# A change to a kernel

A Trainium2 kernel in Tile for eight cores. Each change is traced through the code before it is run; then its result is given, and at the end why.

## The inputs

From the reference program:

~~~python
D_MODEL = 1024
BATCH = 1
SEQ = 2048
DEPTH = 1
MIX_WIDTH = D_MODEL
GLA_HEADS = 4
GLA_DK = 64
GLA_DV = 128
GLA_QK = GLA_HEADS * GLA_DK
GLA_V = GLA_HEADS * GLA_DV
GLA_GATE_RANK = 16
GLA_GATE_NORM = 16.0
HGRN_HEADS = 4
HGRN_DF = 128
HGRN_DV = 128
HGRN_F = HGRN_HEADS * HGRN_DF
HGRN_V = HGRN_HEADS * HGRN_DV
D_FF = 4 * D_MODEL
CHUNK = 64
EPS = 1e-6
IN_SPLITS = (GLA_QK, GLA_QK, GLA_V, GLA_V, GLA_GATE_RANK, HGRN_F, HGRN_F, HGRN_V, HGRN_V)
IN_COLS = sum(IN_SPLITS)
kernel_name = "hybrid_gla_hgrn2_sandwich_block"
_drawn_inputs = setup_float32
def setup_float32(seed: int = 0) -> dict:
    key = jax.random.key(0)
    ks = jax.random.split(key, 16)
    f32 = jnp.float32
    def nrm(k, shape, fan_in):
        return jax.random.normal(k, shape, f32) * (fan_in ** -0.5)
    def gain(k, shape):
        return 1.0 + 0.02 * jax.random.normal(k, shape, f32)
    return {
        "x": jax.random.normal(ks[0], (BATCH, SEQ, D_MODEL), f32),
        "w_in": nrm(ks[1], (DEPTH, D_MODEL, IN_COLS), D_MODEL),
        "w_gk_up": nrm(ks[2], (DEPTH, GLA_GATE_RANK, GLA_QK), GLA_GATE_RANK),
        "b_gk": 0.02 * jax.random.normal(ks[3], (DEPTH, GLA_QK), f32),
        "gla_norm_w": gain(ks[4], (DEPTH, GLA_V)),
        "hgrn_norm_w": gain(ks[5], (DEPTH, HGRN_V)),
        "hgrn_lower_bounds": 0.01 * jax.random.normal(ks[6], (DEPTH + 1, HGRN_F), f32),
        "w_out": nrm(ks[7], (DEPTH, MIX_WIDTH, D_MODEL), MIX_WIDTH),
        "pre_mix_norm": gain(ks[8], (DEPTH, D_MODEL)),
        "post_mix_norm": gain(ks[9], (DEPTH, D_MODEL)),
        "pre_mlp_norm": gain(ks[10], (DEPTH, D_MODEL)),
        "post_mlp_norm": gain(ks[11], (DEPTH, D_MODEL)),
        "w_up": nrm(ks[12], (DEPTH, D_MODEL, D_FF), D_MODEL),
        "w_down": nrm(ks[13], (DEPTH, D_FF, D_MODEL), D_FF),
    }
def setup_float32(seed=0):
    import zlib
    import numpy as np
    out = dict(_drawn_inputs(seed))
    spreads = {}
    factors = {'b_gk': 8.0,
     'gla_norm_w': 74.749,
     'hgrn_norm_w': 70.787,
     'hgrn_lower_bounds': 56.634,
     'post_mix_norm': 10.173,
     'pre_mlp_norm': 41.018,
     'post_mlp_norm': 58.079}
    for name, (base, spread) in spreads.items():
        noise = np.random.default_rng([zlib.crc32(name.encode()), seed]).standard_normal(out[name].shape)
        drawn = base * np.exp(spread * noise) if base else spread * noise
        out[name] = __import__('jax').numpy.asarray(drawn.astype(out[name].dtype))
    for name, factor in factors.items():
        out[name] = (out[name] * factor).astype(out[name].dtype)
    return out
def setup_inputs():
    return {k: jnp.asarray(v).astype(jnp.bfloat16) for k, v in setup_float32(0).items()}
~~~

## The kernel

This version passes the check below. Lines that stand in the diff are not repeated here, as marked.

~~~python
import numpy as np
import concourse.bass as bass
from concourse import mybir
from concourse.replica_groups import get_cc_xor_peer_info
BF = mybir.dt.bfloat16
F32 = mybir.dt.float32
U16 = mybir.dt.uint16
AF = mybir.ActivationFunctionType
OP = mybir.AluOpType
EPS = 1e-6
GROUPS = [list(range(8))]
GMIN = -10.0
FMIN = float(np.exp(GMIN))
def input_shard_spec():
    return {"x": (None, ("core_a", "core_b", "hbm"), None)}
def kernel(tc, ins, outs):
    nc = tc.nc
    out = outs[0]
    w_in, w_out, w_up, w_dn = ins["w_in"][0], ins["w_out"][0], ins["w_up"][0], ins["w_down"][0]
    act, dve, pe, pool, sp = nc.scalar, nc.vector, nc.tensor, nc.gpsimd, nc.sync
    ENG = mybir.EngineType
# ... lines 22 to 36 stand in the diff
        xv = ins["x"][0].rearrange("(a p) d -> a p d", p=128)
        for a in range(2):
            sp.dma_start(out=xt[a][:], in_=xv[a])
        ident = sb.tile([128, 128], BF, name="ident")
        act.dma_start(out=ident[:], in_=ident_d[:, :])
# ... lines 42 to 50 stand in the diff
            st = n // splits
            for s in range(splits):
                sp.dma_start(out=t[:, :, s * st:(s + 1) * st],
# ... lines 54 to 82 stand in the diff
            sp.dma_start(out=t[:], in_=w_up[:, i * 512:(i + 1) * 512].rearrange("(k p) c -> p k c", p=128))
            wu.append(t)
        wd = []
        for i in range(8):
# ... lines 87 to 127 stand in the diff
        dve.tensor_tensor(out=sm[:, 1, :], in0=l0, in1=sm[:, 0, :], op=OP.subtract)
        dve.tensor_tensor(out=sm[:, 2, :], in0=l1, in1=sm[:, 0, :], op=OP.subtract)
        act.activation(sm[:, 3:5, :], sm[:, 1:3, :], AF.Exp)
        dve.tensor_tensor(out=sm[:, 5, :], in0=sm[:, 3, :], in1=sm[:, 4, :], op=OP.add)
        dve.reciprocal(sm[:, 5, :], sm[:, 5, :])
        lb = sb.tile([128, 3, 4], F32, name="lb")
        dve.tensor_tensor(out=sm[:, 6, :], in0=sm[:, 3, :], in1=sm[:, 5, :], op=OP.mult)
# ... lines 135 to 179 stand in the diff
            act.activation(ua[:, j, :], pu[:, j, :], AF.Abs, bias=vT[:, 24 + j:25 + j])
# ... lines 181 to 221 stand in the diff
                            pe.matmul(pst[q * 64:(q + 1) * 64, i, :], lhsT=ktok[:, t, a, q * 64:(q + 1) * 64],
# ... lines 223 to 276 stand in the diff
                o0 = c * 128
                s = 2 * c
                pe.matmul(p[:, s, :], lhsT=kg[pr, t, o0:o0 + 128], rhs=qd[pr, t, o0:o0 + 128], start=True, stop=True)
                for l in (32, 64, 128):
                    hl = l // 2
                    for m in range(128 // l):
                        b0 = m * l
# ... lines 284 to 300 stand in the diff
        lw = sb.tile([128, 7, 6], F32, name="lw")
        dve.tensor_copy(out=lw[:, 6, :], in_=bm[:, 7, :])
        for r in range(5, -1, -1):
# ... lines 304 to 328 stand in the diff
                v0 = vt[:, 0, h * 128:(h + 1) * 128]
                v1 = vt[:, 1, h * 128:(h + 1) * 128]
# ... lines 331 to 392 stand in the diff
            for hh in range(2):
# ... lines 394 to 407 stand in the diff
            for a in range(2):
                for arm in tc.SwitchCoreId([ENG.Pool], n=128):
                    r = arm.logical % 8
                    if r == 0:
                        cc.wait_entry_barrier(synchronizes=[])
                        tot = sum(bin(get_cc_xor_peer_info(arm.logical + q, q, node_id_4=arm.node_id_4).peer_dma_mask).count("1") for q in range(1, 8))
                        cc.wait_inc(cc.sems[a], tot, acquire=[stage[a][:]])
                    else:
                        peer = get_cc_xor_peer_info(arm.logical, r, node_id_4=arm.node_id_4)
                        cc.remote_dma(stage[a][:, r - 1, :], ys[a][:], remote_sem=cc.sems[a], pid=peer.peer_pid,
                                      routing_id=peer.peer_routing_id, dma_engine_mask=peer.peer_dma_mask)
                sp.dma_start(out=ov[a, :, 0:1, :], in_=ys[a][:].unsqueeze(1))
                sp.dma_start(out=ov[a, :, 1:8, :], in_=stage[a][:])
~~~

## The check

Each version is built for the chip and then run in the instruction-level simulator with its race detector on. The run must end, and the outputs must be finite and agree with the reference within bounds. A version can fail by a data race, a semaphore race, a deadlock, NaN or inf, wrong values, a read of memory that it has not written, or a refusal by the build. The simulator fills memory that was never written with NaN and refuses most reads of bytes that still belong to an earlier tile. Tile gives a tile its slot at its first write; tiles of one tag take their slots in the order in which the code first writes them, while other ready work may be reordered; a deadlock over slots is found when the kernel is built. The race detector takes semaphore waits and drains, with what follows from them, as order. Queue order serves between TensorE's matmuls and transposes, except in the row-tile case below; on another engine it does not order a compute instruction's write after an earlier compute instruction's read, whatever the distance. It also counts as data races, when nothing orders them, two engines on one PSUM bank and 32-partition quadrant, reads included; two matmuls from different row tiles of one tiling mode into one bank and quadrant; and two Pool instructions in which different Q7 cores both read or both write the same 16 partitions, the cores being counted from each operand's start partition. A wait on an engine's compute instruction covers its earlier compute instructions. Most reads of SBUF or PSUM bytes last written under another tensor's name are refused, padding included.

## Change 1, to the kernel above

~~~diff
--- before.py
+++ after.py
@@ -22,15 +22,16 @@
     import ml_dtypes
     bf = ml_dtypes.bfloat16
     ident_np = np.eye(128, dtype=np.float32).astype(bf)
-    mask_np = np.triu(np.ones((128, 128), np.uint16))
+    mask_np = np.stack([np.triu(np.ones((128, 128), np.uint16)), np.ones((128, 128), np.uint16), np.triu(np.ones((128, 128), np.uint16))], axis=1)
     rank_np = np.zeros((8, 128, 8), np.float32)
     for c in range(8):
         rank_np[c, :, :c] = 1.0
     ident_d = nc.inline_tensor(ident_np, name="c_ident")
     mask_d = nc.inline_tensor(mask_np, name="c_mask")
     rank_d = nc.inline_tensor(rank_np, name="c_rank")
-    with tc.sbuf_pool(name="sb", bufs=1) as sb, tc.sbuf_pool(name="wp", bufs=9) as wp, \
-            tc.sbuf_pool(name="tmp", bufs=2) as tp, tc.psum_pool(name="ps", bufs=4) as ps:
+    with tc.sbuf_pool(name="sb", bufs=1) as sb, tc.sbuf_pool(name="wp", bufs=8) as wp, \
+            tc.sbuf_pool(name="tmp", bufs=2) as tp, tc.psum_pool(name="ps", bufs=4) as ps, \
+            tc.manual_schedule(engines={ENG.PE, ENG.Activation, ENG.DVE, ENG.Pool}):
         act.preload_act_table_set("natural_log_exp_and_others")
         pid = sp.partition_id()
         xt = [sb.tile([128, 1024], BF, name=f"xt{a}", tag=f"xt{a}") for a in range(2)]
@@ -42,9 +43,9 @@
         vr = sb.tile([34, 128], BF, name="vr")
         r0 = 0
         for nm, n in (("pre_mix_norm", 8), ("pre_mlp_norm", 8), ("gla_norm_w", 4), ("hgrn_norm_w", 4), ("b_gk", 2)):
-            act.dma_start(out=vr[r0:r0 + n, :], in_=ins[nm][0].rearrange("(k p) -> k p", p=128))
+            (act if r0 == 0 else pool).dma_start(out=vr[r0:r0 + n, :], in_=ins[nm][0].rearrange("(k p) -> k p", p=128))
             r0 += n
-        act.dma_start(out=vr[26:34, :], in_=ins["hgrn_lower_bounds"].rearrange("l (k p) -> (l k) p", p=128))
+        pool.dma_start(out=vr[26:34, :], in_=ins["hgrn_lower_bounds"].rearrange("l (k p) -> (l k) p", p=128))
         wtiles = {}
         def wload(name, c0, n, splits=1):
             t = wp.tile([128, 8, 512], BF, name="w", tag="w")
@@ -54,29 +55,29 @@
                              in_=w_in[:, c0 + s * st:c0 + (s + 1) * st].rearrange("(k p) c -> p k c", p=128))
             wtiles[name] = t
         wload("hf", 2064, 512, 2)
+        wload("hq", 1552, 512, 2)
         wglr = sb.tile([128, 8, 16], BF, name="wglr")
         sp.dma_start(out=wglr[:], in_=w_in[:, 1536:1552].rearrange("(k p) c -> p k c", p=128))
         wgk = sb.tile([16, 256], BF, name="wgk")
         sp.dma_start(out=wgk[:], in_=ins["w_gk_up"][0])
-        wload("qk", 0, 512, 2)
+        wload("qk", 0, 512)
         wload("gv", 512, 512)
         wload("hi", 2576, 512)
-        wload("hq", 1552, 512)
         wload("gg", 1024, 512)
         wload("hg", 3088, 512)
-        maskt = sb.tile([128, 128], U16, name="maskt")
-        sp.dma_start(out=maskt[:], in_=mask_d[:, :])
+        maskt = sb.tile([128, 3, 128], U16, name="maskt")
+        sp.dma_start(out=maskt[:], in_=mask_d[:, :, :])
         mrank = sb.tile([128, 8], F32, name="mrank")
         sp.dma_start(out=mrank[:], in_=rank_d[bass.ds(pid, 1)].rearrange("o p r -> (o p) r"))
-        pmx = sb.tile([128, 1024], BF, name="pmx")
-        sp.dma_start(out=pmx[:], in_=ins["post_mix_norm"][0:1, :].to_broadcast([128, 1024]))
-        pml = sb.tile([128, 1024], BF, name="pml")
-        sp.dma_start(out=pml[:], in_=ins["post_mlp_norm"][0:1, :].to_broadcast([128, 1024]))
         wo = []
         for i in range(2):
             t = wp.tile([128, 4, 1024], BF, name="w", tag="w")
             sp.dma_start(out=t[:], in_=w_out[i * 512:(i + 1) * 512, :].rearrange("(k p) c -> p k c", p=128))
             wo.append(t)
+        pmx = sb.tile([128, 1024], BF, name="pmx")
+        sp.dma_start(out=pmx[:], in_=ins["post_mix_norm"][0:1, :].to_broadcast([128, 1024]))
+        pml = sb.tile([128, 1024], BF, name="pml")
+        sp.dma_start(out=pml[:], in_=ins["post_mlp_norm"][0:1, :].to_broadcast([128, 1024]))
         wu = []
         for i in range(8):
             t = wp.tile([128, 8, 512], BF, name="w", tag="w")
@@ -87,41 +88,45 @@
             t = wp.tile([128, 4, 1024], BF, name="w", tag="w")
             sp.dma_start(out=t[:], in_=w_dn[i * 512:(i + 1) * 512, :].rearrange("(k p) c -> p k c", p=128))
             wd.append(t)
-        ones = sb.tile([128, 128], BF, name="ones")
-        dve.memset(ones[:], 1.0 / 128.0)
-        def rstd_of(ss, n):
-            l = tp.tile([128, 1], F32, name="lnv", tag="lnv")
-            act.activation(l[:], ss[:], AF.Ln, bias=epsb[:], scale=1.0 / n)
-            r = tp.tile([128, 1], F32, name="rst", tag="rst")
-            act.activation(r[:], l[:], AF.Exp, scale=-0.5)
-            return r
         epsb = sb.tile([128, 1], F32, name="epsb")
         dve.memset(epsb[:], EPS)
         oneb = sb.tile([128, 1], F32, name="oneb")
         dve.memset(oneb[:], 1.0)
-        vps = ps.tile([128, 34], BF, name="vps", tag="z")
+        ones = sb.tile([128, 128], BF, name="ones")
+        dve.memset(ones[:], 1.0 / 128.0)
+        zero = sb.tile([128, 256], F32, name="zero")
+        dve.memset(zero[:], 0.0)
+        sc_all = sb.tile([128, 8, 3, 128], BF, name="sc_all")
+        pool.memset(sc_all[:].bitcast(F32), 0.0)
+        s0 = sb.tile([128, 8, 128], BF, name="s0")
+        pool.memset(s0[:, 0:4, :].bitcast(F32), 0.0)
+        ssx = sb.tile([128, 2], F32, name="ssx")
+        rx = sb.tile([128, 2], F32, name="rx")
+        jk = tp.tile([128, 1024], BF, name="jk", tag="f2k", bufs=6)
+        act.activation(jk[:], xt[0][:], AF.Square, accum_out=ssx[:, 0:1])
+        jk = tp.tile([128, 1024], BF, name="jk", tag="f2k", bufs=6)
+        dve.scalar_tensor_tensor(out=jk[:], in0=xt[1][:], scalar=1.0, in1=xt[1][:], op0=OP.mult, op1=OP.mult, accum_out=ssx[:, 1:2])
+        act.activation(rx[:], ssx[:], AF.Ln, bias=epsb[:], scale=1.0 / 1024)
+        act.activation(rx[:], rx[:], AF.Exp, scale=-0.5)
+        vps = ps.tile([128, 34], BF, name="vps", tag="s", bufs=2)
         pe.transpose(vps[:], vr[:], ident[0:34, 0:34])
         vT = sb.tile([128, 34], F32, name="vT")
         dve.tensor_copy(out=vT[:], in_=vps[:])
-        def transpose_in(src, dst, col0, a):
-            pt = ps.tile([128, 8, 128], BF, name="pt", tag="z")
-            for k in range(8):
-                pe.transpose(pt[:, k, :], src[:, k * 128:(k + 1) * 128], ident[:])
+        xnT = sb.tile([128, 8, 256], BF, name="xnT", tag="xnT")
+        xps = {}
+        for a in range(2):
+            dg = tp.tile([128, 128], BF, name="dg", tag="dg")
+            dve.tensor_scalar(out=dg[:], in0=ident[:], scalar1=rx[:, a:a + 1], scalar2=None, op0=OP.mult)
             for hh in range(2):
-                dve.tensor_tensor(out=dst[:, hh * 4:hh * 4 + 4, :], in0=pt[:, hh * 4:hh * 4 + 4, :],
-                                  in1=vT[:, col0 + hh * 4:col0 + hh * 4 + 4].unsqueeze(2).to_broadcast([128, 4, 128]), op=OP.mult)
-        xnT = sb.tile([128, 8, 256], BF, name="xnT", tag="xnT")
-        for a in range(2):
-            ss = tp.tile([128, 1], F32, name="ss", tag="ss")
-            jk = tp.tile([128, 1024], BF, name="jk", tag="f2k", bufs=6)
-            if a == 0:
-                act.activation(jk[:], xt[a][:], AF.Square, accum_out=ss[:])
-            else:
-                dve.scalar_tensor_tensor(out=jk[:], in0=xt[a][:], scalar=1.0, in1=xt[a][:], op0=OP.mult, op1=OP.mult, accum_out=ss[:])
-            r = rstd_of(ss, 1024)
-            xn = tp.tile([128, 1024], BF, name="xn", tag="f2k", bufs=6)
-            dve.tensor_scalar(out=xn[:], in0=xt[a][:], scalar1=r[:], scalar2=None, op0=OP.mult)
-            transpose_in(xn, xnT[:, :, a * 128:(a + 1) * 128], 0, a)
+                p = ps.tile([128, 4, 128], F32, name="xp", tag="z")
+                for k in range(4):
+                    pe.matmul(p[:, k, :], lhsT=xt[a][:, (hh * 4 + k) * 128:(hh * 4 + k + 1) * 128], rhs=dg[:], start=True, stop=True)
+                xps[a, hh] = p
+        for a, hh in ((0, 0), (1, 0), (1, 1)):
+            dve.tensor_tensor(out=xnT[:, hh * 4:hh * 4 + 4, a * 128:(a + 1) * 128], in0=xps[a, hh][:],
+                              in1=vT[:, hh * 4:hh * 4 + 4].unsqueeze(2).to_broadcast([128, 4, 128]), op=OP.mult)
+        for k in range(4):
+            act.activation(xnT[:, 4 + k, 0:128], xps[0, 1][:, k, :], AF.Copy, scale=vT[:, 4 + k:5 + k])
         l0, l1 = vT[:, 26:30], vT[:, 30:34]
         sm = sb.tile([128, 8, 4], F32, name="sm")
         dve.tensor_tensor(out=sm[:, 0, :], in0=l0, in1=l1, op=OP.max)
@@ -135,45 +140,48 @@
         dve.tensor_scalar(out=lb[:, 0, :], in0=sm[:, 6, :], scalar1=FMIN, scalar2=None, op0=OP.max)
         dve.tensor_scalar(out=lb[:, 1, :], in0=sm[:, 6, :], scalar1=-1.0, scalar2=1.0, op0=OP.mult, op1=OP.add)
         dve.tensor_scalar(out=lb[:, 2, :], in0=sm[:, 6, :], scalar1=1.0, scalar2=-1.0, op0=OP.mult, op1=OP.add)
-        def zpair(wt, c0, start_ps=None):
+        act.preload_act_table_set("sigmoid_and_others")
+        def zpair(wt, c0):
             p = ps.tile([128, 2, 256], F32, name="zp", tag="z")
             for j in range(2):
                 for k in range(8):
                     pe.matmul(p[:, j, :], lhsT=wt[:, k, c0 + j * 128:c0 + (j + 1) * 128], rhs=xnT[:, k, :], start=(k == 0), stop=(k == 7))
             return p
-        def sigmoid_of(p):
-            e = tp.tile([128, 2, 256], F32, name="sge", tag="f2k", bufs=6)
-            act.activation(e[:], p[:], AF.Exp, scale=-1.0)
-            dve.tensor_scalar(out=e[:], in0=e[:], scalar1=1.0, scalar2=None, op0=OP.add)
-            s = tp.tile([128, 2, 256], F32, name="sgs", tag="f2k", bufs=6)
-            dve.reciprocal(s[:], e[:])
-            return s
         bT = sb.tile([128, 6, 256], F32, name="bT", tag="bT")
         kT = sb.tile([128, 6, 256], BF, name="kT")
         qT = sb.tile([128, 6, 256], BF, name="qT")
-        gT = sb.tile([128, 6, 256], F32, name="gT", tag="T6")
-        zero = sb.tile([128, 256], F32, name="zero")
-        dve.memset(zero[:], 0.0)
-        def scan(t):
-            dve.tensor_tensor_scan(out=bT[:, t, :], data0=gT[:, t, :], data1=zero[:], initial=0.0, op0=OP.add, op1=OP.add)
+        gT = sb.tile([128, 6, 256], F32, name="gT", tag="S1")
+        sgf = []
         for pr in range(2):
             p = zpair(wtiles["hf"], pr * 256)
-            s = sigmoid_of(p)
+            s = tp.tile([128, 2, 256], F32, name="sgf", tag="f2k", bufs=6)
+            act.activation(s[:], p[:], AF.Sigmoid)
+            sgf.append(s)
             for j in range(2):
                 h = pr * 2 + j
-                act.activation(gT[:, 2 + h, :], s[:, j, :], AF.Ln, bias=lb[:, 0, h:h + 1], scale=lb[:, 1, h:h + 1])
-                scan(2 + h)
                 dve.tensor_scalar(out=kT[:, 2 + h, :], in0=s[:, j, :], scalar1=lb[:, 2, h:h + 1], scalar2=lb[:, 1, h:h + 1], op0=OP.mult, op1=OP.add)
-        pg = ps.tile([16, 256], F32, name="pg", tag="z")
+        for pr in range(2):
+            p = zpair(wtiles["hq"], pr * 256)
+            s = tp.tile([128, 2, 256], F32, name="sgq", tag="f2k", bufs=6)
+            act.activation(s[:], p[:], AF.Sigmoid)
+            dve.tensor_tensor(out=qT[:, 2 + pr * 2:4 + pr * 2, :], in0=p[:], in1=s[:], op=OP.mult)
+        act.preload_act_table_set("natural_log_exp_and_others")
+        pg = ps.tile([16, 256], F32, name="pg", tag="s", bufs=2)
         for k in range(8):
             pe.matmul(pg[:], lhsT=wglr[:, k, :], rhs=xnT[:, k, :], start=(k == 0), stop=(k == 7))
         glrT = sb.tile([16, 256], BF, name="glrT")
         dve.tensor_copy(out=glrT[:], in_=pg[:])
         pk = zpair(wtiles["qk"], 256)
-        act.copy(kT[:, 0:2, :], pk[:])
-        pu = ps.tile([128, 2, 256], F32, name="pu", tag="z")
+        pu = ps.tile([128, 2, 256], F32, name="pu", tag="s", bufs=2)
         for j in range(2):
             pe.matmul(pu[:, j, :], lhsT=wgk[:, j * 128:(j + 1) * 128], rhs=glrT[:], start=True, stop=True)
+        def scan(t):
+            dve.tensor_tensor_scan(out=bT[:, t, :], data0=gT[:, t, :], data1=zero[:], initial=0.0, op0=OP.add, op1=OP.add)
+        for h in range(4):
+            act.activation(gT[:, 2 + h, :], sgf[h // 2][:, h % 2, :], AF.Ln, bias=lb[:, 0, h:h + 1], scale=lb[:, 1, h:h + 1])
+            scan(2 + h)
+        exb = sb.tile([128, 6], F32, name="exb")
+        dve.tensor_copy(out=exb[:, 2:6], in_=bT[:, 2:6, 255])
         ua = sb.tile([128, 2, 256], F32, name="ua", tag="ua")
         um = sb.tile([128, 2, 256], F32, name="um", tag="um")
         for j in range(2):
@@ -181,41 +189,92 @@
             dve.tensor_scalar(out=um[:, j, :], in0=pu[:, j, :], scalar1=vT[:, 24 + j:25 + j], scalar2=0.0, op0=OP.add, op1=OP.min)
         act.activation(ua[:], ua[:], AF.Exp, scale=-1.0)
         act.activation(ua[:], ua[:], AF.Ln, bias=oneb[:])
+        dve.tensor_copy(out=kT[:, 0:2, :], in_=pk[:])
         dve.tensor_tensor(out=um[:], in0=um[:], in1=ua[:], op=OP.subtract)
         dve.tensor_scalar(out=gT[:, 0:2, :], in0=um[:], scalar1=1.0 / 16.0, scalar2=GMIN, op0=OP.mult, op1=OP.max)
         for j in range(2):
             scan(j)
+        dve.tensor_copy(out=exb[:, 0:2], in_=bT[:, 0:2, 255])
+        kd = sb.tile([128, 6, 256], BF, name="kd")
+        def kdecay(ts):
+            for t in ts:
+                act.activation(kd[:, t, :], bT[:, t, :], AF.Exp, bias=exb[:, t:t + 1], scale=-1.0)
+                dve.tensor_tensor(out=kd[:, t, :], in0=kd[:, t, :], in1=kT[:, t, :], op=OP.mult)
+        kdecay((2, 3, 4, 5))
         vt = sb.tile([128, 2, 1024], BF, name="vt")
-        for gi, nm in enumerate(("gv", "hi")):
+        def values(gi, nm, eng):
             for a in range(2):
                 p = ps.tile([128, 512], F32, name="vp", tag="z")
                 for k in range(8):
                     pe.matmul(p[:], lhsT=xnT[:, k, a * 128:(a + 1) * 128], rhs=wtiles[nm][:, k, :], start=(k == 0), stop=(k == 7))
-                act.copy(vt[:, a, gi * 512:(gi + 1) * 512], p[:])
+                if eng is act:
+                    act.copy(vt[:, a, gi * 512:(gi + 1) * 512], p[:])
+                else:
+                    dve.tensor_copy(out=vt[:, a, gi * 512:(gi + 1) * 512], in_=p[:])
+        xlt = sb.tile([128, 4, 6, 256], BF, name="xlt", tag="xlt")
+        dq = sb.tile([128, 3, 6, 256], BF, name="dq", tag="S0")
+        qd, kg, qg = dq[:, 0], dq[:, 1], dq[:, 2]
+        LV = (256, 128, 64, 32)
+        xl = {l: xlt[:, li] for li, l in enumerate(LV)}
+        HG, GL = slice(2, 6), slice(0, 2)
+        fl = lambda ap: ap.rearrange("p t i -> p (t i)")
+        def relative(ts, l, eng):
+            n = ts.stop - ts.start
+            d = tp.tile([128, 1024], F32, name="rel", tag="rel", bufs=3)
+            bv = bT[:, ts, :].rearrange("p t (n l) -> p (t n) l", l=l)
+            dv = d[:, 0:n * 256].rearrange("p (m l) -> p m l", l=l)
+            m = n * 256 // l
+            if l == 16:
+                eng.tensor_tensor(out=dv, in0=bv, in1=bv[:, :, 7:8].to_broadcast([128, m, l]), op=OP.subtract)
+            else:
+                hl = l // 2
+                ref = bv[:, :, hl - 1:hl].to_broadcast([128, m, hl])
+                eng.tensor_tensor(out=dv[:, :, 0:hl], in0=ref, in1=bv[:, :, 0:hl], op=OP.subtract)
+                eng.tensor_tensor(out=dv[:, :, hl:], in0=bv[:, :, hl:], in1=ref, op=OP.subtract)
+            return d[:, 0:n * 256]
+        def level(ts, l, d):
+            n = ts.stop - ts.start
+            e = tp.tile([128, 1024], BF, name="ee", tag="ee", bufs=3)
+            act.activation(e[:, 0:n * 256], d, AF.Exp)
+            ev = e[:, 0:n * 256].rearrange("p (m l) -> p m l", l=l)
+            hl = l // 2
+            xvw = xl[l][:, ts, :].rearrange("p t (n l) -> p (t n) l", l=l)
+            kv = kT[:, ts, :].rearrange("p t (n l) -> p (t n) l", l=l)
+            qv = qT[:, ts, :].rearrange("p t (n l) -> p (t n) l", l=l)
+            dve.tensor_tensor(out=xvw[:, :, 0:hl], in0=kv[:, :, 0:hl], in1=ev[:, :, 0:hl], op=OP.mult)
+            dve.tensor_tensor(out=xvw[:, :, hl:], in0=qv[:, :, hl:], in1=ev[:, :, hl:], op=OP.mult)
+        def scaled(ts, dst, srcm, arg, scl):
+            n = ts.stop - ts.start
+            e = tp.tile([128, 1024], BF, name="ee", tag="ee", bufs=3)
+            act.activation(e[:, 0:n * 256], arg, AF.Exp, scale=scl)
+            dve.tensor_tensor(out=fl(dst[:, ts, :]), in0=fl(srcm[:, ts, :]), in1=e[:, 0:n * 256], op=OP.mult)
+        values(0, "gv", act)
+        d = relative(HG, 16, pool)
+        scaled(HG, kg, kT, d, -1.0)
+        scaled(HG, qd, qT, d, 1.0)
+        kdecay((0, 1))
+        for l in (32, 64):
+            level(HG, l, relative(HG, l, pool))
+        values(1, "hi", dve)
         ex = sb.tile([128, 780], BF, name="ex")
-        exb = sb.tile([128, 6], F32, name="exb")
-        dve.tensor_copy(out=exb[:], in_=bT[:, :, 255])
         dve.tensor_copy(out=ex[:, 768:774], in_=exb[:])
         dve.tensor_tensor(out=ex[:, 774:780], in0=exb[:], in1=ex[:, 768:774], op=OP.subtract)
-        kd = sb.tile([128, 6, 256], BF, name="kd")
         ktok = sb.tile([128, 6, 2, 128], BF, name="ktok")
-        for t in (2, 3, 4, 5, 0, 1):
-            act.activation(kd[:, t, :], bT[:, t, :], AF.Exp, bias=exb[:, t:t + 1], scale=-1.0)
-            dve.tensor_tensor(out=kd[:, t, :], in0=kd[:, t, :], in1=kT[:, t, :], op=OP.mult)
         for pr in (1, 2, 0):
-            pt = ps.tile([128, 2, 2, 128], BF, name="ptk", tag="z")
+            pt = ps.tile([128, 2, 2, 128], BF, name="ptk", tag="o", bufs=2)
             for j in range(2):
                 for a in range(2):
                     pe.transpose(pt[:, j, a, :], kd[:, pr * 2 + j, a * 128:(a + 1) * 128], ident[:])
             dve.tensor_copy(out=ktok[:, pr * 2:pr * 2 + 2], in_=pt[:])
+        pqz = zpair(wtiles["qk"], 0)
         for g0, gts in ((2, (2, 3, 4, 5)), (0, (0, 1))):
-            pst = ps.tile([128, 4, 128], F32, name="pst", tag="z")
+            pst = ps.tile([128, 4, 128], F32, name="pst", tag="s", bufs=2)
             for i, t in enumerate(gts):
-                for a in range(2):
-                    if t >= 2:
-                        h = t + 2
+                if t >= 2:
+                    h = t + 2
+                    for a in range(2):
                         pe.matmul(pst[:, i, :], lhsT=ktok[:, t, a, :], rhs=vt[:, a, h * 128:(h + 1) * 128], start=(a == 0), stop=(a == 1))
-                if t < 2:
+                else:
                     for q in range(2):
                         for a in range(2):
                             h = 2 * t + q
@@ -223,54 +282,25 @@
                                       rhs=vt[:, a, h * 128:(h + 1) * 128], start=(a == 0), stop=(a == 1))
             n = len(gts)
             dve.tensor_copy(out=ex[:, g0 * 128:(g0 + n) * 128].rearrange("p (t v) -> p t v", v=128), in_=pst[:, 0:n, :])
+        dve.tensor_scalar(out=qT[:, 0:2, :], in0=pqz[:], scalar1=0.125, scalar2=None, op0=OP.mult)
+        for l in (128, 256):
+            level(HG, l, relative(HG, l, pool))
+        relg = {}
+        for l in (16, 32):
+            relg[l] = relative(GL, l, pool)
         exall = sb.tile([128, 8, 780], BF, name="exall", tag="S1")
         with tc.collective(replica_groups=GROUPS, shared_outs=[exall[:]], sems=1) as cc:
             inc = cc.remote_dma_broadcast_einops(exall[:], ex[:], remote_sem=cc.sems[0], repeat="R p f -> S p R f")
             cc.wait_inc(cc.sems[0], inc, acquire=[exall[:]])
-        sc_all = sb.tile([128, 8, 3, 128], BF, name="sc_all", tag="T6")
-        pool.memset(sc_all[:].bitcast(F32), 0.0)
-        p = zpair(wtiles["qk"], 0)
-        act.activation(qT[:, 0:2, :], p[:], AF.Copy, scale=0.125)
+        scaled(HG, qg, qT, fl(bT[:, HG, :]), 1.0)
+        gz = {}
         for pr in range(2):
-            p = zpair(wtiles["hq"], pr * 256)
-            s = sigmoid_of(p)
-            dve.tensor_tensor(out=qT[:, 2 + pr * 2:4 + pr * 2, :], in0=p[:], in1=s[:], op=OP.mult)
-        def rel(ts, n, l, ref, eng):
-            d = tp.tile([128, 768], F32, name="rel", tag="rel")
-            bv = bT[:, ts, :].rearrange("p t (n l) -> p (t n) l", l=l)
-            dv = d[:].rearrange("p (m l) -> p m l", l=l)
-            eng.tensor_tensor(out=dv, in0=bv, in1=bv[:, :, ref:ref + 1].to_broadcast([128, 3 * n, l]), op=OP.subtract)
-            return d, dv
-        xl = {}
-        xlt = sb.tile([128, 4, 6, 256], BF, name="xlt", tag="xlt")
-        dq = sb.tile([128, 3, 6, 256], BF, name="dq", tag="S0")
-        qd, kg, qg = dq[:, 0], dq[:, 1], dq[:, 2]
-        for li, l in enumerate((256, 128, 64, 32)):
-            xl[l] = xlt[:, li]
-        for gi, ts in enumerate((slice(3, 6), slice(0, 3))):
-            for li, l in enumerate((256, 128, 64, 32)):
-                n = 256 // l
-                d, dv = rel(ts, n, l, l // 2 - 1, dve if l in (256, 64) else pool)
-                e = tp.tile([128, 768], BF, name="ee", tag="ee")
-                ev = e[:].rearrange("p (m l) -> p m l", l=l)
-                act.activation(ev[:, :, 0:l // 2], dv[:, :, 0:l // 2], AF.Exp, scale=-1.0)
-                act.activation(ev[:, :, l // 2:], dv[:, :, l // 2:], AF.Exp)
-                xvw = xl[l][:, ts, :].rearrange("p t (n l) -> p (t n) l", l=l)
-                kv = kT[:, ts, :].rearrange("p t (n l) -> p (t n) l", l=l)
-                qv = qT[:, ts, :].rearrange("p t (n l) -> p (t n) l", l=l)
-                dve.tensor_tensor(out=xvw[:, :, 0:l // 2], in0=kv[:, :, 0:l // 2], in1=ev[:, :, 0:l // 2], op=OP.mult)
-                dve.tensor_tensor(out=xvw[:, :, l // 2:], in0=qv[:, :, l // 2:], in1=ev[:, :, l // 2:], op=OP.mult)
-            d, _ = rel(ts, 16, 16, 7, dve)
-            fl = lambda ap: ap.rearrange("p t i -> p (t i)")
-            for dst, srcm, argap, scl in ((qd, qT, d[:], 1.0), (kg, kT, d[:], -1.0), (qg, qT, fl(bT[:, ts, :]), 1.0)):
-                e = tp.tile([128, 768], BF, name="ee", tag="ee")
-                act.activation(e[:], argap, AF.Exp, scale=scl)
-                dve.tensor_tensor(out=fl(dst[:, ts, :]), in0=fl(srcm[:, ts, :]), in1=e[:], op=OP.mult)
+            gz["gg", pr] = zpair(wtiles["gg"], pr * 256)
         def hslice(h):
             if h < 4:
                 return h // 2, slice(64 * (h % 2), 64 * (h % 2) + 64)
             return h - 2, slice(0, 128)
-        for h in (4, 5, 6, 7, 0, 1, 2, 3):
+        def scores(h):
             t, pr = hslice(h)
             p = ps.tile([128, 3, 128], F32, name="scp", tag="s", bufs=2)
             for c in range(2):
@@ -284,17 +314,29 @@
                         pe.matmul(p[b0:b0 + hl, s, b0 + hl:b0 + l], lhsT=xl[l][pr, t, o0 + b0:o0 + b0 + hl],
                                   rhs=xl[l][pr, t, o0 + b0 + hl:o0 + b0 + l], start=True, stop=True)
             pe.matmul(p[:, 1, :], lhsT=xl[256][pr, t, 0:128], rhs=xl[256][pr, t, 128:256], start=True, stop=True)
-            act.copy(sc_all[:, h, 1, :], p[:, 1, :])
-            for s in (0, 2):
-                dve.copy_predicated(sc_all[:, h, s, :], maskt[:], p[:, s, :])
+            dve.copy_predicated(sc_all[:, h], maskt[:], p[:])
+        scores(4)
+        scaled(GL, kg, kT, relg[16], -1.0)
+        scaled(GL, qd, qT, relg[16], 1.0)
+        scores(5)
+        level(GL, 32, relg[32])
+        level(GL, 64, relative(GL, 64, dve))
+        scores(6)
+        level(GL, 128, relative(GL, 128, dve))
+        level(GL, 256, relative(GL, 256, dve))
+        scores(7)
+        scaled(GL, qg, qT, fl(bT[:, GL, :]), 1.0)
+        for pr in range(2):
+            gz["hg", pr] = zpair(wtiles["hg"], pr * 256)
+        act.preload_act_table_set("silu_and_others")
         sg = sb.tile([128, 8, 256], BF, name="sg", tag="sgt")
         for gi, nm in enumerate(("gg", "hg")):
             for pr in range(2):
-                p = zpair(wtiles[nm], pr * 256)
-                s = sigmoid_of(p)
-                for j in range(2):
-                    h = gi * 4 + pr * 2 + j
-                    dve.scalar_tensor_tensor(out=sg[:, h, :], in0=p[:, j, :], scalar=vT[:, 16 + h:17 + h], in1=s[:, j, :], op0=OP.mult, op1=OP.mult)
+                h = gi * 4 + pr * 2
+                act.activation(sg[:, h:h + 2, :], gz[nm, pr][:], AF.Silu)
+        act.preload_act_table_set("natural_log_exp_and_others")
+        for h in range(4):
+            scores(h)
         bm = sb.tile([128, 8, 6], F32, name="bm")
         dve.tensor_tensor(out=bm[:], in0=exall[:, :, 768:774], in1=exall[:, :, 774:780], op=OP.add)
         dve.tensor_tensor(out=bm[:], in0=bm[:], in1=mrank[:].unsqueeze(2).to_broadcast([128, 8, 6]), op=OP.mult)
@@ -304,25 +346,24 @@
             dve.tensor_tensor(out=lw[:, r, :], in0=lw[:, r + 1, :], in1=bm[:, r + 1, :], op=OP.add)
         act.activation(lw[:], lw[:], AF.Exp)
         dve.tensor_tensor(out=lw[:], in0=lw[:], in1=mrank[:, 0:7].unsqueeze(2).to_broadcast([128, 7, 6]), op=OP.mult)
-        s0f = sb.tile([128, 6, 128], F32, name="s0f")
-        s0 = sb.tile([128, 8, 128], BF, name="s0")
-        pool.memset(s0[:, 0:4, :].bitcast(F32), 0.0)
-        for t in range(6):
-            dve.tensor_scalar(out=s0f[:, t, :], in0=exall[:, 0, t * 128:(t + 1) * 128], scalar1=lw[:, 0, t:t + 1], scalar2=None, op0=OP.mult)
-            for r in range(1, 7):
-                if r < 6:
-                    parts = [(slice(0, 128), s0f[:, t, :])]
-                elif t >= 2:
-                    parts = [(slice(0, 128), s0[:, t + 2, :])]
-                else:
-                    parts = [(slice(64 * q, 64 * q + 64), s0[64 * q:64 * q + 64, 2 * t + q, :]) for q in range(2)]
-                for pr, dst in parts:
-                    dve.scalar_tensor_tensor(out=dst, in0=exall[pr, r, t * 128:(t + 1) * 128], scalar=lw[pr, r, t:t + 1],
-                                             in1=s0f[pr, t, :], op0=OP.mult, op1=OP.add)
+        for g0, gts in ((2, (2, 3, 4, 5)), (0, (0, 1))):
+            pc = ps.tile([128, 4, 128], F32, name="pc", tag="z")
+            for i, t in enumerate(gts):
+                dgs = tp.tile([128, 7, 128], BF, name="dgs", tag="dgs", bufs=2)
+                for r in range(7):
+                    dve.tensor_scalar(out=dgs[:, r, :], in0=ident[:], scalar1=lw[:, r, t:t + 1], scalar2=None, op0=OP.mult)
+                for r in range(7):
+                    pe.matmul(pc[:, i, :], lhsT=dgs[:, r, :], rhs=exall[:, r, t * 128:(t + 1) * 128], start=(r == 0), stop=(r == 6))
+            if g0 == 2:
+                act.copy(s0[:, 4:8, :], pc[:])
+            else:
+                for t in range(2):
+                    for q in range(2):
+                        act.copy(s0[64 * q:64 * q + 64, 2 * t + q, :], pc[64 * q:64 * q + 64, t, :])
         yT = sb.tile([128, 8, 256], BF, name="yT")
-        for hp in (2, 3, 0, 1):
+        PO = {}
+        def attend(hp):
             po = ps.tile([128, 2, 256], F32, name="po", tag="o", bufs=2)
-            sq = tp.tile([128, 2, 256], BF, name="sq", tag="b1k", bufs=6)
             for j in range(2):
                 h = hp * 2 + j
                 t, pr = hslice(h)
@@ -331,62 +372,123 @@
                 pe.matmul(po[:, j, :], lhsT=v0, rhs=sc_all[:, h, 0:2, :].rearrange("p s i -> p (s i)"), start=True, stop=False)
                 pe.matmul(po[:, j, 128:256], lhsT=v1, rhs=sc_all[:, h, 2, :], start=False, stop=False)
                 pe.matmul(po[:, j, :], lhsT=s0[:, h, :], rhs=qg[:, t, :], start=False, stop=True)
+            sq = tp.tile([128, 2, 256], BF, name="sq", tag="b1k", bufs=6)
             act.activation(sq[:], po[:], AF.Square)
-            pss = ps.tile([128, 512], F32, name="pss", tag="z")
+            PO[hp] = (po, sq)
+        def headnorm(hp):
+            po, sq = PO[hp]
+            pss = ps.tile([128, 512], F32, name="pss", tag="s", bufs=2)
             pe.matmul(pss[:], lhsT=ones[:], rhs=sq[:].rearrange("p j i -> p (j i)"), start=True, stop=True)
             ln = tp.tile([128, 512], F32, name="ln", tag="f2k", bufs=6)
             act.activation(ln[:], pss[:], AF.Ln, bias=epsb[:])
             rs = tp.tile([128, 512], BF, name="rs", tag="b1k", bufs=6)
             act.activation(rs[:], ln[:], AF.Exp, scale=-0.5)
-            gs = tp.tile([128, 512], BF, name="gs", tag="b1k", bufs=6)
-            dve.tensor_tensor(out=gs[:], in0=rs[:], in1=sg[:, hp * 2:hp * 2 + 2, :].rearrange("p j i -> p (j i)"), op=OP.mult)
-            dve.tensor_tensor(out=yT[:, hp * 2:hp * 2 + 2, :].rearrange("p j i -> p (j i)"), in0=po[:].rearrange("p j i -> p (j i)"), in1=gs[:], op=OP.mult)
-        hres, hnT = [], []
-        KORD = (4, 5, 6, 7, 0, 1, 2, 3)
-        def sumsq(halves):
-            ssp = tp.tile([128, 2], F32, name="ssp", tag="ssp")
+            gs = tp.tile([128, 2, 256], BF, name="gs", tag="b1k", bufs=6)
+            dve.tensor_tensor(out=gs[:].rearrange("p j i -> p (j i)"), in0=rs[:], in1=sg[:, hp * 2:hp * 2 + 2, :].rearrange("p j i -> p (j i)"), op=OP.mult)
+            for j in range(2):
+                h = hp * 2 + j
+                dve.scalar_tensor_tensor(out=yT[:, h, :], in0=po[:, j, :], scalar=vT[:, 16 + h:17 + h], in1=gs[:, j, :], op0=OP.mult, op1=OP.mult)
+        HP = (2, 3, 0, 1)
+        mixp = {}
+        def mixout(a, hp):
             for hh in range(2):
-                jk = tp.tile([128, 512], BF, name="jk2", tag="b1k", bufs=6)
-                act.activation(jk[:], halves[hh], AF.Square, accum_out=ssp[:, hh:hh + 1])
-            ss = tp.tile([128, 1], F32, name="ss", tag="ss")
-            dve.tensor_tensor(out=ss[:], in0=ssp[:, 0:1], in1=ssp[:, 1:2], op=OP.add)
-            return ss
-        for a in range(2):
-            pm = []
-            for hh in range(2):
-                p = ps.tile([128, 512], F32, name="mixp", tag="z")
-                for i, k in enumerate(KORD):
-                    pe.matmul(p[:], lhsT=yT[:, k, a * 128:(a + 1) * 128], rhs=wo[k // 4][:, k % 4, hh * 512:(hh + 1) * 512], start=(i == 0), stop=(i == 7))
-                pm.append(p)
-            r = rstd_of(sumsq([p[:] for p in pm]), 1024)
-            hr = sb.tile([128, 1024], F32, name=f"hr{a}", tag=("xnT", "sgt")[a])
-            ssp = tp.tile([128, 2], F32, name="ssp", tag="ssp")
+                if (a, hh) not in mixp:
+                    mixp[a, hh] = ps.tile([128, 512], F32, name="mixp", tag="z")
+                for j in range(2):
+                    k = hp * 2 + j
+                    pe.matmul(mixp[a, hh][:], lhsT=yT[:, k, a * 128:(a + 1) * 128], rhs=wo[k // 4][:, k % 4, hh * 512:(hh + 1) * 512],
+                              start=(hp == HP[0] and j == 0), stop=(hp == HP[3] and j == 1))
+        attend(HP[0])
+        attend(HP[1])
+        headnorm(HP[0])
+        attend(HP[2])
+        headnorm(HP[1])
+        mixout(0, HP[0])
+        attend(HP[3])
+        headnorm(HP[2])
+        mixout(0, HP[1])
+        headnorm(HP[3])
+        mixout(0, HP[2])
+        mixout(0, HP[3])
+        for hp in HP:
+            mixout(1, hp)
+        def post(a, pm, w, res, outs_, rstd):
+            ssp = tp.tile([128, 2], F32, name="ssp", tag="ssp", bufs=4)
+            mw = []
             for hh in range(2):
                 c = slice(hh * 512, (hh + 1) * 512)
-                t1 = tp.tile([128, 512], F32, name="t1", tag="f2k", bufs=6)
-                dve.scalar_tensor_tensor(out=t1[:], in0=pm[hh][:], scalar=r[:], in1=pmx[:, c], op0=OP.mult, op1=OP.mult)
-                dve.tensor_tensor(out=hr[:, c], in0=t1[:], in1=xt[a][:, c], op=OP.add)
-            r2 = rstd_of(sumsq([hr[:, 0:512], hr[:, 512:1024]]), 1024)
-            hn = tp.tile([128, 1024], BF, name="hn", tag="f2k", bufs=6)
-            dve.tensor_scalar(out=hn[:], in0=hr[:], scalar1=r2[:], scalar2=None, op0=OP.mult)
+                q = tp.tile([128, 512], BF, name="jk2", tag="b1k", bufs=6)
+                act.activation(q[:], pm[hh], AF.Square, accum_out=ssp[:, hh:hh + 1])
+                t = tp.tile([128, 512], F32, name="mw", tag="f2k", bufs=6)
+                dve.tensor_tensor(out=t[:], in0=pm[hh], in1=w[:, c], op=OP.mult)
+                mw.append(t)
+            ss = tp.tile([128, 1], F32, name="ss", tag="ss", bufs=4)
+            dve.tensor_tensor(out=ss[:], in0=ssp[:, 0:1], in1=ssp[:, 1:2], op=OP.add)
+            r = rstd(ss)
+            for hh in range(2):
+                c = slice(hh * 512, (hh + 1) * 512)
+                for o in outs_:
+                    dve.scalar_tensor_tensor(out=o[:, c], in0=mw[hh][:], scalar=r[:], in1=res[:, c], op0=OP.mult, op1=OP.add)
+                yield hh, mw, r
+        def rstd_plain(ss):
+            l = tp.tile([128, 1], F32, name="lnv", tag="lnv", bufs=4)
+            act.activation(l[:], ss[:], AF.Ln, bias=epsb[:], scale=1.0 / 1024)
+            r = tp.tile([128, 1], F32, name="rst", tag="rst", bufs=4)
+            act.activation(r[:], l[:], AF.Exp, scale=-0.5)
+            return r
+        hres, hnT, l2s, r4s = [], [], [], []
+        def residual(a):
+            hb = sb.tile([128, 1024], BF, name=f"hb{a}", tag=("kT", "qT")[a])
+            hr = sb.tile([128, 1024], F32, name=f"hr{a}", tag=("xnT", "sgt")[a])
             ht = sb.tile([128, 8, 128], BF, name=f"hnT{a}", tag=("ua", "um")[a])
-            transpose_in(hn, ht, 8, a)
+            pt = ps.tile([128, 8, 128], BF, name="pt", tag="s", bufs=2)
+            for hh, mw, r in post(a, [mixp[a, 0][:], mixp[a, 1][:]], pmx, xt[a], [hb], rstd_plain):
+                for k in range(hh * 4, hh * 4 + 4):
+                    pe.transpose(pt[:, k, :], hb[:, k * 128:(k + 1) * 128], ident[:])
+                dve.tensor_tensor(out=ht[:, hh * 4:hh * 4 + 4, :], in0=pt[:, hh * 4:hh * 4 + 4, :],
+                                  in1=vT[:, 8 + hh * 4:12 + hh * 4].unsqueeze(2).to_broadcast([128, 4, 128]), op=OP.mult)
+            hnT.append(ht)
             hres.append(hr)
-            hnT.append(ht)
+            return hr, mw, r
+        def residual_rest(a, hr, mw, r):
+            for hh in range(2):
+                c = slice(hh * 512, (hh + 1) * 512)
+                dve.scalar_tensor_tensor(out=hr[:, c], in0=mw[hh][:], scalar=r[:], in1=xt[a][:, c], op0=OP.mult, op1=OP.add)
+            ss = tp.tile([128, 1], F32, name="ss", tag="ss", bufs=4)
+            jk = tp.tile([128, 1024], BF, name="jk", tag="f2k", bufs=6)
+            act.activation(jk[:], hr[:], AF.Square, accum_out=ss[:])
+            l2 = sb.tile([128, 1], F32, name=f"l2{a}")
+            act.activation(l2[:], ss[:], AF.Ln, bias=epsb[:], scale=1.0 / 1024)
+            r4 = sb.tile([128, 1], F32, name=f"r4{a}")
+            act.activation(r4[:], l2[:], AF.Exp, scale=-2.0)
+            dve.tensor_scalar(out=r4[:], in0=r4[:], scalar1=1.0 / 1024, scalar2=None, op0=OP.mult)
+            dve.tensor_scalar(out=l2[:], in0=l2[:], scalar1=-1.0, scalar2=None, op0=OP.mult)
+            l2s.append(l2)
+            r4s.append(r4)
         uT = [sb.tile([128, 32, 128], BF, name=f"uT{a}", tag=("xlt", "bT")[a]) for a in range(2)]
+        def up(a, i):
+            p = ps.tile([128, 4, 128], F32, name="up", tag=("z", "o")[a], bufs=(4, 2)[a])
+            for f in range(4):
+                for k in range(8):
+                    pe.matmul(p[:, f, :], lhsT=wu[i][:, k, f * 128:(f + 1) * 128], rhs=hnT[a][:, k, :], start=(k == 0), stop=(k == 7))
+            rl = tp.tile([128, 4, 128], BF, name="rl", tag="b1k", bufs=6)
+            act.activation(rl[:], p[:], AF.Relu)
+            dve.tensor_tensor(out=uT[a][:, i * 4:i * 4 + 4, :], in0=rl[:], in1=rl[:], op=OP.mult)
+        rr0 = residual(0)
+        up(0, 0)
+        up(0, 1)
+        rr1 = residual(1)
+        residual_rest(0, *rr0)
+        up(0, 2)
+        residual_rest(1, *rr1)
+        for i in range(3):
+            up(1, i)
         stage = [sb.tile([128, 7, 1024], BF, name=f"stage{a}", tag=("S0", "S1")[a]) for a in range(2)]
         for a in range(2):
             pool.memset(stage[a][:].bitcast(F32), 0.0)
-        order = [(0, 0), (0, 1), (0, 2), (1, 0), (1, 1), (1, 2)] + [(a, i) for i in range(3, 8) for a in range(2)]
-        for a, i in order:
-            if True:
-                p = ps.tile([128, 4, 128], F32, name="up", tag="z")
-                for f in range(4):
-                    for k in range(8):
-                        pe.matmul(p[:, f, :], lhsT=wu[i][:, k, f * 128:(f + 1) * 128], rhs=hnT[a][:, k, :], start=(k == 0), stop=(k == 7))
-                rl = tp.tile([128, 4, 128], BF, name="rl", tag="b1k", bufs=6)
-                act.activation(rl[:], p[:], AF.Relu)
-                dve.tensor_tensor(out=uT[a][:, i * 4:i * 4 + 4, :], in0=rl[:], in1=rl[:], op=OP.mult)
+        for i in range(3, 8):
+            for a in range(2):
+                up(a, i)
         ys = []
         for a in range(2):
             pm = []
@@ -394,14 +496,16 @@
                 p = ps.tile([128, 512], F32, name="dnp", tag=("s", "o")[a], bufs=2)
                 for f in range(32):
                     pe.matmul(p[:], lhsT=uT[a][:, f, :], rhs=wd[f // 4][:, f % 4, hh * 512:(hh + 1) * 512], start=(f == 0), stop=(f == 31))
-                pm.append(p)
-            r = rstd_of(sumsq([p[:] for p in pm]), 1024)
+                pm.append(p[:])
+            def rstd_mlp(ss, a=a):
+                l = tp.tile([128, 1], F32, name="lnv", tag="lnv", bufs=4)
+                act.activation(l[:], ss[:], AF.Ln, bias=epsb[:], scale=r4s[a][:])
+                r = tp.tile([128, 1], F32, name="rst", tag="rst", bufs=4)
+                act.activation(r[:], l[:], AF.Exp, scale=-0.5, bias=l2s[a][:])
+                return r
             y = sb.tile([128, 1024], BF, name=f"y{a}", tag=f"xt{a}")
-            for hh in range(2):
-                c = slice(hh * 512, (hh + 1) * 512)
-                t1 = tp.tile([128, 512], F32, name="t1", tag="f2k", bufs=6)
-                dve.scalar_tensor_tensor(out=t1[:], in0=pm[hh][:], scalar=r[:], in1=pml[:, c], op0=OP.mult, op1=OP.mult)
-                dve.tensor_tensor(out=y[:, c], in0=t1[:], in1=hres[a][:, c], op=OP.add)
+            for _ in post(a, pm, pml, hres[a], [y], rstd_mlp):
+                pass
             ys.append(y)
         ov = out[0].rearrange("(r a p) d -> a p r d", a=2, p=128)
         with tc.collective(replica_groups=GROUPS, shared_outs=[s[:] for s in stage], sems=2) as cc:
~~~

### Trace

1. Hunks in order.
- Header: `mask_np` becomes [128,3,128], `wp` goes from 9 to 8 buffers, and `tc.manual_schedule` fixes the order on PE, ACT, DVE and Pool.
- DMAs: some `vr` rows move to Pool, `hq` loads second, `maskt` grows, `pmx`/`pml` move behind `wo`.
- Front: the transposed, normed `xnT` comes from matmuls with a diagonal `dg`; `vps` moves to tag "s".
- Gates: Sigmoid tables; `gT` takes tag "S1"; `sc_all` gets its own slot.
- Middle: `relative`, `level`, `scaled`; `rel` and `ee` have 3 buffers; the collective stands after the Pool subtractions.
- Scores: one `copy_predicated`; gates stay in PSUM as `gz`, then Silu.
- State: `pc` matmuls with `dgs`. Output: `attend`/`headnorm`/`mixout` interleaved.
- Tail: `post`, `residual`, `hb` in tags "kT"/"qT", MLP norm folded into `r4`/`l2`; `up` uses tags "z" and "o".

2. Does SBUF fit? Bytes per partition, padded to 32.
- Constants: xt 4096, ident 256, vr 256, wglr 256, wgk 512, maskt 768, mrank 32, pmx+pml 4096, epsb+oneb 64, ones 256, zero 1024: 11616.
- sc_all 6144, s0 2048, ssx+rx 64, vT 160, xnT 4096, sm 128, lb 64: 24320.
- bT/uT1 8192, kT+qT 6144, S1 14336, glrT 512, exb 32, ua+um 4096: 57632.
- kd 3072, vt 4096, xlt 12288, S0 14336, ex 1568, ktok 3072, sgt 4096, bm+lw 384, yT 4096, l2/r4 128: 104768.
- `wp` 65536: 170304.
- tmp: f2k 12288, dg 512, rel 12288, ee 6144, dgs 3584, b1k 6144, small 512, which is 41472.
- Total 211776. The Trainium skill gives about 208 KiB usable, 212992. It fits with 1216 bytes left, provided `hb` shares with `kT` and `qT`; those carry that name both as variable and as `name=`.

3. PSUM: z 4 + s 2 + o 2 is 8 banks, each tile at most 2048 bytes. `pt` [128,8,128] BF is 2048. It fits.

4. Can tag "z" deadlock under fixed order? First writes: xp 1–4, hf 5–6, hq 7–8, pk 9, gv 10–11, hi 12–13, pqz 14, gg 15–16, hg 17–18, pc 19–20, mixp 21–24, then up.
- Tile 13 has a slot once pk is gone; `dve.tensor_copy(out=kT[:, 0:2, :], in_=pk[:])` precedes every DVE `values` copy.
- Tile 18 needs pqz gone; the 0.125 `tensor_scalar` stands before `scores(4)`.
- Tiles 15–18 fill all four; pc needs Silu, and Silu needs only those tiles.
- `up(0,0)` needs a mixp[0] bank, released by the Square and `mw` reads in `residual(0)`.

No release waits behind its own claimant.

5. Tags "s" and "o". "s" runs vps, pg, pu, two pst, eight scp, four pss, two pt, dnp; each is evacuated before the second-next is written. "o": after po(2) and po(3), `headnorm(HP[0])` frees the first before `attend(HP[2])`, and `headnorm(HP[1])` precedes `attend(HP[3])`. `up(1, i)` follows. No cycle.

6. SBUF rings. f2k: jk, jk, sgf, sgf, sgq, sgq exactly fill 6; later four `mw` live plus one `jk` is 5. `rel`: relg[16] and relg[32] hold two, and the third is HG 256's slot, freed by its `level` before GL 64 is written. b1k: tile 7 needs sq(2), read by the first pss matmul. `dgs`, 2 buffers: tile t+2 waits for seven matmuls that need only earlier ones.

7. Weights, 8 slots: hf, hq, qk, gv, hi, gg, hg, wo0, then wo1 over hf, wu0 over hq, wu1 over gv, up to wu7 over wo0. SP is not in `manual_schedule`, so wo1's wait for a slot need not hold `pmx`; `maskt`, `mrank` and `wgk` stand ahead of it. wd0 waits for `up(1,0)`, which needs no later load. This closes.

8. Could Pool block on `cc.wait_inc` while something else needs it? All `relative(..., pool)` calls stand before the collective; GL 64, 128 and 256 pass `dve`. The next Pool work is the stage memsets. Closed.

9. `exall` now reuses "S1" after `gT`. Might a peer write into bytes that `scan` still reads? `shared_outs=[exall[:]]` makes exall an output of the collective, and a collective has ready signals that its peers wait for. `ex` is itself computed from `bT`, so this core's own broadcast follows its last scan; a faster peer depends on the ready signal alone, whose wait is not among the printed lines. Nothing printed breaks it.

10. PSUM collisions. In `post`, ACT Square and DVE multiply read the same `pm` bank; as one tensor's same-bank accesses from two engines, Tile orders them. In `residual`, transposes 4–7 wait on `hb`'s second half, which DVE writes after its read of `pt[:, 0:4]`. In xp, ACT reads only `xps[0, 1]` and DVE the other three. In GLA scores h=0 and h=1 use different row tiles, but different banks; h=2 waits for DVE's evacuation.

11. Accumulation. The Trainium skill says `first_mm` clears a whole bank's bits on the 32-partition quadrants the matmul writes. `pc` and `pst` finish one group before the next starts. Each mixp owns a bank, `start` only at hp=2, j=0 and `stop` at hp=1, j=1. xp never accumulates. `po` keeps its sequential pattern.

12. Values. xp[d,tok] = x·r through the diagonal, with r rounded to bf16, a small per-token scale error. `relative` gives ref−b and b−ref by halves, so one Exp replaces the signed pair; l=16 keeps b−ref with −1 and +1. `exb[:, 2:6]` and `exb[:, 0:2]` are each written before the `kdecay` using them. The mask's all-ones middle copies s=1 entirely, and the diagonal blocks' full matmul writes every element read. `pc` mirrors s0's head layout; unwritten halves stay zero from the memset.

13. MLP fold: with L=ln(var+eps), unscaled relu² is exp(L) too large. `r4`=exp(−2L)/1024 makes ss·r4 the true mean square; `bias=l2s[a]`, holding −L, restores exp(−L). `r4` reads `l2` before it is negated, so L is the right sign. Correct, eps included.

14. Tables: Ln/Exp, then Sigmoid, then Ln/Exp, then Silu, then Ln/Exp again, each behind its preload. The Trainium skill does not list a `silu_and_others` set; the name follows the listed pattern. Each DVE instruction reads at most one PSUM tensor, and Pool reads only SBUF.

15. Weighing: no certain fault was found. The riskiest access is the remote write into "S1" after `gT`, closed by `shared_outs=[exall[:]]`; next are the 1216 spare bytes. Rounding of diagonals to bf16 should stay within bounds. The forecast is that the version passes.

Verdict before the run: it passes the check (chance of passing: 73 in 100).

### Result

The version passed the check.

## Why change 1 passed

A near version was refused by the build:

~~~text
ValueError: Not enough space for pool "tmp" with 42.25 kb per partition, max_allocated=0 in MemoryType.SB. There was 27.53125 kb per partition left
Pool allocated at kernel.py:40
~~~

From that version to this one:

~~~diff
--- before.py
+++ after.py
@@ -30,5 +30,5 @@
     mask_d = nc.inline_tensor(mask_np, name="c_mask")
     rank_d = nc.inline_tensor(rank_np, name="c_rank")
-    with tc.sbuf_pool(name="sb", bufs=1) as sb, tc.sbuf_pool(name="wp", bufs=9) as wp, \
+    with tc.sbuf_pool(name="sb", bufs=1) as sb, tc.sbuf_pool(name="wp", bufs=8) as wp, \
             tc.sbuf_pool(name="tmp", bufs=2) as tp, tc.psum_pool(name="ps", bufs=4) as ps, \
             tc.manual_schedule(engines={ENG.PE, ENG.Activation, ENG.DVE, ENG.Pool}):
@@ -151,5 +151,5 @@
         kT = sb.tile([128, 6, 256], BF, name="kT")
         qT = sb.tile([128, 6, 256], BF, name="qT")
-        gT = sb.tile([128, 6, 256], F32, name="gT", tag="T6")
+        gT = sb.tile([128, 6, 256], F32, name="gT", tag="S1")
         sgf = []
         for pr in range(2):
@@ -350,5 +350,5 @@
             pc = ps.tile([128, 4, 128], F32, name="pc", tag="z")
             for i, t in enumerate(gts):
-                dgs = tp.tile([128, 7, 128], BF, name="dgs", tag="dgs", bufs=3)
+                dgs = tp.tile([128, 7, 128], BF, name="dgs", tag="dgs", bufs=2)
                 for r in range(7):
                     dve.tensor_scalar(out=dgs[:, r, :], in0=ident[:], scalar1=lw[:, r, t:t + 1], scalar2=None, op0=OP.mult)
~~~

On-chip space could have broken most easily. Three lines keep it right: the pool line with `bufs=8` for "wp", `gT` in `tag="S1"`, and `dgs` with `bufs=2`.

The near version differs in exactly these. Its "wp" had nine 8192-byte buffers, `gT` held 6144 bytes alone under `tag="T6"`, and `dgs` had three 1792-byte buffers. The message gives 42.25 kb needed for "tmp", 43264 bytes, and 27.53125 kb left, 28192 bytes: a shortage of 15072.

The three edits recover 8192 + 6144 + 1792 = 16128 bytes. "tmp" now needs 41472, 42528 are left, and 1056 remain. Reverting any one of them would overrun by arithmetic (not run).

The rule, that a pool larger than the space left is refused, comes from the message. Sharing S1 costs nothing: `stage` already sizes that tag at 14336. As for order, `ex` is computed from `exb`, hence from the scans that read `gT`, so this core's own send follows those scans. That does not order a faster peer's write into `exall`, which is declared in `shared_outs=[exall[:]]`: that write rests on the collective's ready signal, which the printed lines do not show, and the run that passed is the evidence for it.

The trace in hindsight. The forecast was right. Step 2 decided it: its sums recount to 170304 outside "tmp" and 41472 inside. Its "1216 bytes left" is false: the message implies 1056, so 160 bytes lie outside the sum or the limit, which the skill page gives only as about 208 KiB. Step 15 repeats "1216 spare bytes"; again 1056.

Step 9 rested on the ready signal, not in printed lines; the simulator pass settles that doubt for the check. Step 14 rested on the unlisted set name `silu_and_others`; the run accepted it. In step 8, `cc.wait_inc` by default holds no engine at all, so Pool could not block there; later accesses of `exall` wait.

To carry over. When a change adds or widens tiles in a nearly full SBUF, sum each tag's largest tile times its bufs in bytes, and treat "about 208 KiB" as uncertain by a few hundred bytes.
